# A change to a kernel

A Trainium2 kernel in Tile for eight cores. Each change is traced through the code before it is run; then its result is given, and at the end why.

## The inputs

From the reference program:

~~~python
D_MODEL = 1024
BATCH = 1
SEQ = 256
DEPTH = 2
N_MIXERS = 2
N_CONV_LAYERS = (DEPTH + 1) // 2
N_ATTN_LAYERS = DEPTH // 2
D_FF = 2816
CONV_WIDTH = 31
DIFF_HEAD_DIM = 64
N_DIFF_HEADS = D_MODEL // (2 * DIFF_HEAD_DIM)
Q_BLOCK = 128
EPS = 1e-6
kernel_name = "hybrid_conformer_conv_diff_attn_macaron"
_drawn_inputs = setup_float32
def setup_float32(seed: int = 0) -> dict:
    key = jax.random.key(0)
    ks = jax.random.split(key, 24)
    D, F, W, H, d = D_MODEL, D_FF, CONV_WIDTH, N_DIFF_HEADS, DIFF_HEAD_DIM
    NC, NA = N_CONV_LAYERS, N_ATTN_LAYERS
    nrm = lambda k, shape, s: jax.random.normal(k, shape, jnp.float32) * s
    gain = lambda k, shape: 1.0 + nrm(k, shape, 0.02)
    return {
        "x": nrm(ks[0], (BATCH, SEQ, D), 1.0),
        "ffn_norm": gain(ks[1], (DEPTH, 2, D)),
        "ffn_w_in": nrm(ks[2], (DEPTH, 2, D, 2 * F), D ** -0.5),
        "ffn_w_out": nrm(ks[3], (DEPTH, 2, F, D), F ** -0.5),
        "mix_norm": gain(ks[4], (DEPTH, D)),
        "conv_w_in": nrm(ks[5], (NC, D, 2 * D), D ** -0.5),
        "conv_b_in": nrm(ks[6], (NC, 2 * D), 0.02),
        "conv_dw": nrm(ks[7], (NC, W, D), W ** -0.5),
        "conv_dw_b": nrm(ks[8], (NC, D), 0.02),
        "conv_ln_g": gain(ks[9], (NC, D)),
        "conv_ln_b": nrm(ks[10], (NC, D), 0.02),
        "conv_w_out": nrm(ks[11], (NC, D, D), D ** -0.5),
        "conv_b_out": nrm(ks[12], (NC, D), 0.02),
        "attn_w_qkv": nrm(ks[13], (NA, D, 3 * D), D ** -0.5),
        "attn_q_norm": gain(ks[14], (NA, d)),
        "attn_k_norm": gain(ks[15], (NA, d)),
        "attn_lq1": nrm(ks[16], (NA, d), 0.1),
        "attn_lk1": nrm(ks[17], (NA, d), 0.1),
        "attn_lq2": nrm(ks[18], (NA, d), 0.1),
        "attn_lk2": nrm(ks[19], (NA, d), 0.1),
        "attn_subln_g": gain(ks[20], (NA, 2 * d)),
        "attn_w_out": nrm(ks[21], (NA, D, D), D ** -0.5),
    }
def setup_float32(seed=0):
    import zlib
    import numpy as np
    out = dict(_drawn_inputs(seed))
    spreads = {}
    factors = {'ffn_norm': 3.373,
     'mix_norm': 2.917,
     'conv_b_in': 3.73,
     'conv_ln_g': 3.484,
     'conv_ln_b': 3.742,
     'attn_q_norm': 7.459,
     'attn_k_norm': 7.827,
     'attn_subln_g': 6.488}
    for name, (base, spread) in spreads.items():
        noise = np.random.default_rng([zlib.crc32(name.encode()), seed]).standard_normal(out[name].shape)
        drawn = base * np.exp(spread * noise) if base else spread * noise
        out[name] = __import__('jax').numpy.asarray(drawn.astype(out[name].dtype))
    for name, factor in factors.items():
        out[name] = (out[name] * factor).astype(out[name].dtype)
    return out
def setup_inputs():
    return {k: jnp.asarray(v).astype(jnp.bfloat16) for k, v in setup_float32(0).items()}
~~~

## The kernel

This version passes the check below. Parts that the changes do not touch are left out, as marked.

~~~python
import math
import numpy as np
import concourse.bass as bass
from concourse import mybir
BF = mybir.dt.bfloat16
F32 = mybir.dt.float32
F16 = mybir.dt.float16
ACTF = mybir.ActivationFunctionType
ALU = mybir.AluOpType
AX = mybir.AxisListType
EPS = 1e-6
D = 1024
# ... lines 13 to 49 left out
ORDER = []
class Task:
    __slots__ = ("eng", "dur", "fn", "deps", "name", "prio", "start", "end", "succ", "ready", "idx", "h", "banks", "new", "cols")
    def __init__(self, eng, dur, fn, deps, name, ready):
        self.eng, self.dur, self.fn, self.deps, self.name, self.ready = eng, dur, fn, deps, name, ready
        self.succ = []
        self.h = None
        self.banks = ()
        self.new = False
        self.cols = 0.0
class Sched:
    SAME = {"PE": 0.0, "DVE": 0.13, "ACT": 0.1, "POOL": 0.1, "DMA": 0.0, "SP": 0.0}
    def __init__(self):
        self.tasks = []
        self.bank = {}
        self.h = None
        self.uses = {}
    def lat(self, a, b):
# ... lines 68 to 74 stand in the diff
    def add(self, eng, dur, fn, deps=(), banks=(), name="", ready=0.0, new=False, cols=None):
        deps = [d for d in deps if d is not None]
        t = Task(eng, dur, fn, deps, name, ready)
        for b in banks:
            if b in self.bank:
                t.deps.append(self.bank[b])
            self.bank[b] = t
            self.uses.setdefault(b, []).append(t)
        t.h, t.banks, t.new = self.h, tuple(banks), new
        t.cols = (dur * 1950.0 if cols is None else cols) if eng == "PE" else 0.0
        t.idx = len(self.tasks)
        self.tasks.append(t)
        return t
    def listed(self):
        for t in self.tasks:
            for d in t.deps:
                d.succ.append(t)
# ... lines 92 to 99 left out
        free = {}
        order = []
# ... lines 102 to 118 left out
    def run(self):
        order = [self.tasks[i] for i in ORDER] if ORDER else self.listed()
        assert len(order) == len(self.tasks) == len(set(id(t) for t in order))
        free = {}
# ... lines 123 to 149 left out
def mm(n, c=1):
    return c * max(64, n) / 1950.0
def dv(n):
    return 0.07 + n / 960.0
def ac(n):
    return 0.1 + n / 1200.0
def kernel(tc, ins, outs):
    nc = tc.nc
    pid = nc.sync.partition_id()
# ... lines 159 to 162 left out
    wo = ins["ffn_w_out"][:, :, :, :].rearrange("a b f d -> (a b) f d")
    ET = mybir.EngineType
    with tc.sbuf_pool(name="sb", bufs=1) as sb, tc.psum_pool(name="ps", bufs=1) as ps, tc.manual_schedule(
        engines={ET.PE, ET.Activation, ET.DVE, ET.Pool, ET.SP}
    ):
        xr = [sb.tile([128, D], BF, name=f"xr{h}", tag=f"snd{h}", bufs=2) for h in range(2)]
        warm = sb.tile([128, 512], BF, name="warm")
        nc.vector.memset(warm[:], 0.0)
        cst = sb.tile([128, 144], BF, name="cst")
        ident = cst[:, 0:128]
        S16 = cst[:, 128:144]
        c64 = sb.tile([128, 256], BF, name="c64")
        S64 = c64[:].rearrange("p (c m) -> p c m", c=4)
        idh = sb.tile([128, 128], F16, name="idh")
        nc.sync.dma_start(out=xr[0][:], in_=x[0, 0:128, :])
        nc.scalar.dma_start(out=cst[:], in_=const_dram[:, 0:144])
        nc.sync.dma_start(out=xr[1][:], in_=x[0, 128:256, :])
        V1 = sb.tile([48, 128], BF, name="V1")
        nc.scalar.dma_start(out=V1[0:32, :], in_=ins["ffn_norm"][:, :, :].rearrange("a b (k p) -> (a b k) p", p=128))
        nc.scalar.dma_start(out=V1[32:48, :], in_=ins["mix_norm"][:, :].rearrange("a (k p) -> (a k) p", p=128))
        mhalf = sb.tile([128, 4], F32, name="mhalf")
# ... lines 184 to 200 stand in the diff
            nc.gpsimd.memset(qz[h][:], 0.0)
            for q in range(2):
                nc.gpsimd.memset(zx[h][q][:], 0.0)
        V3 = sb.tile([16, 128], BF, name="V3")
        nc.gpsimd.memset(V3[:], 0.0)
        w_in = [[None] * 8 for _ in range(4)]
        w_out = [[None] * 3 for _ in range(4)]
        def load_ffn(i, fine):
            step = 1 if fine else 2
            for k in range(0, 8, step):
                t = sb.tile([128, 2, step, F8], BF, name=f"win{i}_{k}")
                for g in range(2):
                    nc.sync.dma_start(out=t[:, g], in_=wi[:, i, k : k + step, g, bass.ds(pid * F8, F8)])
                for j in range(step):
                    w_in[i][k + j] = t[:, :, j]
            for j, (o, n) in enumerate(FK):
# ... lines 217 to 224 stand in the diff
        xo = sb.tile([16, 2, D], BF, name="xo")
        nc.sync.dma_start(out=xo[:], in_=x[0].rearrange("(h t) d -> t h d", h=2)[bass.ds(pid * 16, 16), :, :])
        nc.sync.dma_start(out=V3[0:1, :], in_=ins["conv_ln_g"][:, :])
        nc.sync.dma_start(out=V3[1:2, :], in_=ins["conv_ln_b"][:, :])
        nc.sync.dma_start(out=V3[2:10, :], in_=ins["conv_b_out"][:, :].rearrange("a (k p) -> (a k) p", p=128))
        dwb = sb.tile([1, 128], BF, name="dwb")
        nc.sync.dma_start(out=dwb[:], in_=ins["conv_dw_b"][:, :])
        cbias = sb.tile([128, 2, 128], BF, name="cbias")
        cb = ins["conv_b_in"][:, :].rearrange("a (g c) -> a g c", g=2)
        nc.sync.dma_start(out=cbias[:], in_=cb[:, :, bass.ds(pid * 128, 128)].broadcast_to([128, 2, 128]))
        ci = ins["conv_w_in"][:, :, :].rearrange("a (k p) (g f) -> p (a k) g f", p=128, g=2)
        wc = []
        for k in range(8):
            t = sb.tile([128, 2, 128], BF, name=f"wc{k}")
# ... lines 239 to 246 stand in the diff
        nc.gpsimd.memset(V4[:], 0.0)
        for c in range(2):
            nc.sync.dma_start(out=V4[0:1, c * 64 : c * 64 + 64], in_=ins["attn_q_norm"][:, :])
            nc.sync.dma_start(out=V4[1:2, c * 64 : c * 64 + 64], in_=ins["attn_k_norm"][:, :])
        nc.sync.dma_start(out=V4[2:3, :], in_=ins["attn_subln_g"][:, :])
        btab = sb.tile([128, 256], BF, name="btab")
        nc.sync.dma_start(out=btab[:], in_=bias_dram[bass.ds(pid, 1), :, :].rearrange("a p f -> (a p) f"))
        lamv = sb.tile([128, 4, 64], BF, name="lamv")
        for j, n in enumerate(["attn_lq1", "attn_lk1", "attn_lq2", "attn_lk2"]):
            nc.sync.dma_start(out=lamv[:, j], in_=ins[n][:, :].broadcast_to([128, 64]))
        qi = ins["attn_w_qkv"][:, :, :].rearrange("a (k p) (g f) -> p (a k) g f", p=128, g=3)
# ... lines 258 to 268 stand in the diff
        rcv = [[sb.tile([128, D], F16, name=f"rcv{i}_{h}") for h in range(2)] for i in range(NB)]
        xg = [[sb.tile([128, 16, 8], F16, name=f"xg{i}_{h}") for h in range(2)] for i in range(NB - 1)]
        gat = [[sb.tile([128, 8, 16, 8], F16, name=f"gat{i}_{h}") for h in range(2)] for i in range(NB - 1)]
        rs_s = [[sb.tile([16, 1], F32, name=f"rss{i}_{h}") for h in range(2)] for i in range(NB - 1)]
# ... lines 273 to 282 stand in the diff
            A = S.add
            T = {}
            W = {}
            def bank(name, b, shape, dt):
                t = ps.tile(shape, dt, name=name, tag=b, bufs=1)
                return t
            def fill(b, n):
                p = bank(f"fill{len(T)}", b, [128, 512], F32)
                T["fill", len(T)] = p
                for _ in range(n):
                    nc.tensor.matmul(p[:], warm[:, 0:128], warm[:], start=True, stop=True)
            S.fill = fill
            def bcast(dst, src, deps, dur, name, **kw):
                s = sems.pop(0)
                def go():
                    inc = cc.remote_dma_broadcast_einops(dst, src, remote_sem=s, **kw)
# ... lines 299 to 305 stand in the diff
            def c0():
                nc.vector.tensor_copy(idh[:], ident)
            t_idh = A("DVE", 0.15, c0, ready=2.6, name="idh")
            t_idf2 = A(
                "DVE", 0.15, lambda: nc.vector.tensor_scalar(out=idh2[:], in0=ident, scalar1=2.0, scalar2=None, op0=ALU.mult), [t_idh], ready=5, name="idh2"
            )
            def v1():
                p = bank("pv1", "y0", [128, 48], BF)
                T["pv1"] = p
                nc.tensor.transpose(p[:], V1[:], ident[0:48, 0:48])
            t = A("PE", 0.04, v1, banks=["y0"], ready=3.8, name="pv1", new=True)
            t_gT = A("DVE", 0.12, lambda: nc.vector.tensor_copy(gT[:].rearrange("p a b -> p (a b)"), T["pv1"][:]), [t], banks=["y0"], name="gT")
            t_f05g = A(
                "DVE", 0.12, lambda: nc.vector.tensor_scalar(out=f05g[:], in0=gT[:], scalar1=0.5, scalar2=None, op0=ALU.mult), [t_gT], ready=6, name="f05g"
            )
            xgT0 = [sb.tile([128, 8, 128], F16, name=f"xgT0_{h}") for h in range(2)]
            r0 = [sb.tile([128, 1], F32, name=f"r0_{h}") for h in range(2)]
            junk = sb.tile([128, D], BF, name="junk")
            t_x0 = [[None] * 8 for _ in range(2)]
            t_r = {}
            def px(h, c):
                S.h = h
                b = f"w{h}{c}"
                def go():
                    p = bank(f"px{h}_{c}", b, [128, 512], BF)
                    T[f"px{h}{c}"] = p
                    for k in range(4):
                        kk = c * 4 + k
                        nc.tensor.transpose(p[:, k * 128 : (k + 1) * 128], xr[h][:, kk * 128 : (kk + 1) * 128], ident)
                t = A("PE", 0.43, go, banks=[b], ready=3.1 + 0.8 * h, name=f"px{h}{c}", new=True)
                if h == 1 and c == 1:
                    def ev(k):
                        kk = 4 + k
# ... lines 339 to 341 left out
                else:
# ... lines 343 to 349 left out
                    t2 = A("DVE", 0.6, ev2, [t, t_gT], banks=[b], name=f"xe{h}{c}")
# ... lines 351 to 367 left out
                t_r[0, h] = A("POOL", 0.51, lambda: nc.gpsimd.tensor_tensor(out=r0[h][:], in0=ms[:], in1=mhalf[:, 0:1], op=ALU.pow), [b], name=f"r0{h}")
# ... lines 369 to 371 left out
            t_xres = [None, None]
            def split(h, src, f, t_src, banks, nm):
                hi = sb.tile([128, 128], F16, name=f"hi{nm}", tag=f"hi{h}", bufs=3)
                lo = sb.tile([128, 128], F16, name=f"lo{nm}", tag=f"lo{h}", bufs=3)
                a = A("DVE", 0.2, lambda: nc.vector.tensor_scalar(out=hi[:], in0=src(), scalar1=f, scalar2=None, op0=ALU.mult), t_src, banks=banks, name=f"hi{nm}")
                b = A(
                    "DVE",
                    0.2,
                    lambda: nc.vector.scalar_tensor_tensor(out=lo[:], in0=src(), scalar=f, in1=hi[:], op0=ALU.mult, op1=ALU.subtract),
# ... lines 381 to 385 left out
                t_xres[h] = b
            def load_res(h):
                S.h = h
                b = f"w{h}2"
                def go():
                    p = bank(f"pres{h}", b, [128, 128], BF)
                    T["pres", h] = p
                    for k in range(8):
# ... lines 394 to 403 stand in the diff
                    p = bank("p" + name, b, [128, n], BF)
                    T[name] = p
# ... lines 406 to 417 stand in the diff
                return gat[i - 1][h][:].rearrange("p r t k -> p (r t) k")[:, :, k]
# ... lines 419 to 437 stand in the diff
                    dst = sd[0][:, c * 512 : (c + 1) * 512]
                    if c == 0:
                        if scale is None:
                            nc.vector.tensor_copy(dst, py[0][:])
                        else:
                            nc.vector.tensor_scalar(out=dst, in0=py[0][:], scalar1=scale, scalar2=None, op0=ALU.mult)
                    else:
                        if scale is None:
                            nc.scalar.copy(dst, py[1][:])
                        else:
# ... lines 448 to 453 stand in the diff
                    cc.wait_inc(s, inc, acquire=[rcv[i][h][:]])
                t = A("POOL", 0.07, go, [e0, e1], name=f"a2a{i}_{h}.trig")
                return A("DMA", 0.73, None, [t], name=f"a2a{i}_{h}")
            def red(i, h, half, g, t_a2a, add=None, add_dep=None):
                S.h = h
                b = f"w{h}0"
                xhi, xlo = xres[h]
                t_in = t_xres[h]
                f = 0.5 if half else 1.0
                def pre():
                    p = bank(f"pr{i}_{h}", b, [128, 128], F32)
                    T["pr", i, h] = p
                    eye = idh2 if half else idh
                    nc.tensor.matmul(p[:], eye[:], xhi[:], start=True, stop=False)
                    nc.tensor.matmul(p[:], eye[:], xlo[:], start=False, stop=False)
                def mms():
                    p = T["pr", i, h]
                    for k in range(8):
                        nc.tensor.matmul(p[:, k * 16 : (k + 1) * 16], rcv[i][h][:, k * 128 : (k + 1) * 128], S16, start=False, stop=k == 7)
                a = A("PE", mm(128, 2), pre, [t_in, t_idf2], banks=[b], name=f"pre{i}_{h}", new=True)
                m = A("PE", 0.22, mms, [a, t_a2a], banks=[b], name=f"red{i}_{h}", cols=128)
                gv = f05g if half else gT
                def xgo():
                    nc.vector.tensor_tensor(
                        out=xg[i][h][:].rearrange("p t k -> p k t"),
                        in0=T["pr", i, h][:].rearrange("p (k t) -> p k t", k=8),
                        in1=gv[:, g, :].unsqueeze(2).broadcast_to([128, 8, 16]),
                        op=ALU.mult,
# ... lines 482 to 488 stand in the diff
                    lambda: nc.scalar.activation(sq[:].rearrange("p a b -> p (a b)"), T["pr", i, h][:], ACTF.Square, scale=f),
                    [e],
                    banks=[b],
                    name=f"sq{i}_{h}",
                )
                if add is None:
                    split(h, lambda: T["pr", i, h][:], f, [m], [b], f"{i}_{h}")
                else:
                    xb = sb.tile([128, 8, 16], F32, name=f"xb{h}")
                    def xbo():
                        nc.vector.scalar_tensor_tensor(
# ... lines 500 to 502 left out
                            in1=add.unsqueeze(2).broadcast_to([128, 8, 16]),
                            op0=ALU.mult,
                            op1=ALU.add,
                        )
                    x_ = A("DVE", 0.26, xbo, [m, add_dep], banks=[b], name=f"xb{i}_{h}")
                    split(h, lambda: xb[:].rearrange("p a b -> p (a b)"), 1.0, [x_], [], f"{i}_{h}")
                b1 = f"w{h}1"
# ... lines 510 to 518 stand in the diff
                    0.07,
                    lambda: nc.vector.tensor_scalar(out=ms[:], in0=T["pm", i, h][:], scalar1=EPS, scalar2=None, op0=ALU.add),
                    [m2],
                    banks=[b1],
                    name=f"ms{i}_{h}",
                )
                p_ = A("POOL", 0.51, lambda: nc.gpsimd.tensor_tensor(out=rs_s[i][h][:], in0=ms[:], in1=mhalf[0:16, 0:1], op=ALU.pow), [e2], name=f"rs{i}_{h}")
                t_r[i + 1, h] = bcast(rs_g[i][h][:], rs_s[i][h][:], [p_], 0.02, f"rsg{i}_{h}", repeat="R p f -> S (R p) f")
            def win(i, f, h, j, ks, ready=0.0):
                S.h = h
                b = f"w{h}{j}"
                o, n = FK[j]
                def go():
                    if ks[0] == 0:
                        T["pw", i, h, j] = bank(f"pw{i}_{h}_{j}", b, [128, 2, n], F32)
                    for k in ks:
                        nc.tensor.matmul(T["pw", i, h, j][:], lhs(i, h, k), w_in[f][k][:, :, o : o + n], start=k == 0, stop=k == 7)
                deps = [t_x0[h][k] for k in ks] if i == 0 else [t_gat[i, h]]
                return A("PE", mm(2 * n, len(ks)), go, deps, banks=[b], name=f"win{i}_{h}_{j}_{ks[0]}", ready=ready, new=ks[0] == 0)
            t_silu = {}
            def fpost(i, f, h, j, dep):
# ... lines 540 to 568 left out
                if j == 1:
                    e = A("ACT", 0.2, lambda: nc.scalar.copy(hT[:], T["pt", i, h, j][:]), [t], banks=[b], name=f"hT{i}_{h}_{j}")
                else:
                    e = A("DVE", 0.16, lambda: nc.vector.tensor_copy(hT[:], T["pt", i, h, j][:]), [t], banks=[b], name=f"hT{i}_{h}_{j}")
                return (e, lambda: hT[:], w_out[f][j])
            def ffn(i, f):
                out = []
                if i == 0:
                    last = {}
                    for k in range(8):
                        for h in range(2):
                            for j in range(3):
                                last[h, j] = win(i, f, h, j, [k], ready=(4.7, 5.8, 6.9, 8.0)[k // 2])
                    for h in range(2):
                        parts = [fpost(i, f, h, j, last[h, j]) for j in range(3)]
                        out.append(y_out(i, h, parts))
                    return out
                for h in range(2):
                    parts = []
                    for j in range(3):
# ... lines 589 to 595 stand in the diff
                vs = {}
                for h in range(2):
                    S.h = h
# ... lines 599 to 605 stand in the diff
                        for k in ks:
                            nc.tensor.matmul(T["pab", h][:], lhs(i, h, k), wc[k][:].rearrange("p a b -> p (a b)"), start=k == 0, stop=k == 7)
                    for ks in (list(range(0, 4)), list(range(4, 8))):
                        t = A("PE", mm(256, 4), lambda ks=ks, f=mm_ab: f(ks), [t_gat[i, h]], banks=[b0], name=f"ab{h}", new=ks[0] == 0)
                    def abo(g, h=h, ab=ab):
                        sl = slice(g * 128, g * 128 + 128)
                        nc.vector.scalar_tensor_tensor(out=ab[:, sl], in0=T["pab", h][:, sl], scalar=rvec(i, h)[:], in1=cbias[:, g], op0=ALU.mult, op1=ALU.add)
# ... lines 613 to 640 stand in the diff
                    A("ACT", 0.2, lambda h=h, vt=vt: nc.scalar.copy(vt[:], T["pc", h][:]), [t], banks=[b2], name=f"v{h}")
                    t_st = (t_st, S.tasks[-1])
                    vs[h] = (vt, t_st)
                res = []
                for h in range(2):
                    S.h = h
                    b0 = f"w{h}0"
# ... lines 648 to 651 left out
                    vn = sb.tile([128, 128], F16, name=f"vn{h}")
                    hc = sb.tile([128, 128], F16, name=f"hc{h}")
                    t = A("DVE", 0.28, lambda h=h, mv=mv: nc.vector.bn_aggr(mv[:], st_g[h][:].rearrange("p r f -> p (r f)")), [t_st[0]], name=f"mv{h}")
                    t = A("DVE", 0.07, lambda ve=ve, mv=mv: nc.vector.tensor_scalar(out=ve[:], in0=mv[:, 1:2], scalar1=EPS, scalar2=None, op0=ALU.add), [t], name=f"ve{h}")
                    t = A("POOL", 0.51, lambda rl=rl, ve=ve: nc.gpsimd.tensor_tensor(out=rl[:], in0=ve[:], in1=mhalf[:, 0:1], op=ALU.pow), [t], name=f"rl{h}")
                    t = A(
                        "DVE",
                        0.26,
                        lambda vn=vn, vt=vt, mv=mv, rl=rl: nc.vector.tensor_scalar(out=vn[:], in0=vt[:], scalar1=mv[:, 0:1], scalar2=rl[:], op0=ALU.subtract, op1=ALU.mult),
# ... lines 661 to 675 left out
            def prep_attn(t_v4):
# ... lines 677 to 679 left out
                R = 45.0
# ... lines 681 to 687 left out
                t_b = A("DVE", 0.07, lambda: nc.vector.tensor_scalar(out=gsub[:], in0=vT4[:, 2:3], scalar1=1.0 - LINIT, scalar2=None, op0=ALU.mult), [t_v4], name="gsub")
                t_c = A("DVE", 0.13, lambda: nc.vector.tensor_tensor(out=pr[:, 0], in0=lamv[:, 0], in1=lamv[:, 1], op=ALU.mult), ready=R, name="lam0")
                t_d = A("DVE", 0.13, lambda: nc.vector.tensor_tensor(out=pr[:, 1], in0=lamv[:, 2], in1=lamv[:, 3], op=ALU.mult), [t_c], name="lam1")
                t_e = A("DVE", 0.2, lambda: nc.vector.tensor_reduce(out=s2[:], in_=pr[:], axis=AX.X, op=ALU.add), [t_d], name="lams")
# ... lines 692 to 701 left out
            def attn(i, pa):
                t_gqk, t_gsub, t_expl, t_nlam = pa
                vv = [sb.tile([128, 128], F16, name=f"vv{h}") for h in range(2)]
                t_kT, t_vv, t_exp, res = [], [], [], []
                def one(h):
                    S.h = h
                    b0, b1, b2 = (f"w{h}{j}" for j in range(3))
                    r = rvec(i, h)
                    qk = sb.tile([128, 4, 64], F32, name=f"qk{h}", tag=f"w1k{h}")
                    sq = sb.tile([128, 4, 64], F32, name=f"qsq{h}")
# ... lines 712 to 730 left out
                    t = A("DVE", 0.26, lambda: nc.vector.tensor_scalar(out=vv[h][:], in0=T["pv", h][:], scalar1=r[:], scalar2=None, op0=ALU.mult), [t, t_r[i, h]], banks=[b1], name=f"vv{h}")
                    t_vv.append(t)
                    t = A("DVE", 0.34, lambda: nc.vector.tensor_reduce(out=s4[:], in_=sq[:], axis=AX.X, op=ALU.add), [t_sq], name=f"s4{h}")
                    t = A("DVE", 0.07, lambda: nc.vector.tensor_scalar(out=m4[:], in0=s4[:], scalar1=1.0 / 64, scalar2=EPS, op0=ALU.mult, op1=ALU.add), [t], name=f"m4{h}")
                    t = A("POOL", 0.98, lambda: nc.gpsimd.tensor_tensor(out=r4[:], in0=m4[:], in1=mhalf[:], op=ALU.pow), [t], name=f"r4{h}")
                    t = A("DVE", 0.34, lambda: nc.vector.tensor_tensor(out=qn[:], in0=qk[:], in1=r4[:].unsqueeze(2).broadcast_to([128, 4, 64]), op=ALU.mult), [t, t_qk], name=f"qn{h}")
# ... lines 737 to 745 left out
                    tz = []
                    for c in range(2):
                        sl = slice(c * 64, c * 64 + 64)
# ... lines 749 to 795 left out
                    t = A("DVE", 0.13, lambda: nc.vector.tensor_scalar(out=cc_[:], in0=rc[:], scalar1=sm[:, 0:1], scalar2=nlam[:], op0=ALU.mult, op1=ALU.mult), [t, t_nlam], name=f"cc{h}")
                    t_es = A("DVE", 0.13, lambda: nc.vector.tensor_scalar(out=es[:], in0=sm[:, 0:1], scalar1=sm[:, 0:1], scalar2=EPS, op0=ALU.mult, op1=ALU.mult), te, name=f"es{h}")
# ... lines 798 to 809 left out
                    t_aT = A("DVE", 0.06 + nk / 1900, lambda: nc.vector.tensor_copy(aT[:], T["pat", h][:]), [t], banks=[b1], name=f"aT{h}")
# ... lines 811 to 814 left out
                    def poo():
                        T["poo", h] = bank(f"poo{h}", b0, [128, 128], F32)
                        for b in range(h + 1):
                            nc.tensor.matmul(T["poo", h][:], aT[:, b * 128 : (b + 1) * 128], vv[b][:], start=b == 0, stop=b == h)
                    t2 = A("PE", mm(128, h + 1), poo, [t_aT] + t_vv, banks=[b0], name=f"poo{h}", new=True)
                    t = A("PE", mm(128, h + 1), po, [t_aT] + t_vv, banks=[b2], name=f"po{h}", new=True)
                    t_oT = A("DVE", 0.26, lambda: nc.vector.tensor_scalar(out=oT[:], in0=T["po", h][:], scalar1=gsub[:], scalar2=None, op0=ALU.mult), [t, t_gsub], banks=[b2], name=f"oT{h}")
# ... lines 822 to 824 left out
                    t = A("ACT", 0.25, lambda: nc.scalar.activation(junk[:, h * 128 : h * 128 + 128], T["poo", h][:], ACTF.Square, accum_out=so[:]), [t2], banks=[b0], name=f"so{h}")
                    t = A("DVE", 0.07, lambda: nc.vector.tensor_scalar(out=mo[:], in0=so[:], scalar1=1.0 / 128, scalar2=es[:], op0=ALU.mult, op1=ALU.add), [t, t_es], name=f"mo{h}")
                    t = A("POOL", 0.51, lambda: nc.gpsimd.tensor_tensor(out=ro[:], in0=mo[:], in1=mhalf[:, 0:1], op=ALU.pow), [t], name=f"ro{h}")
                    res.append(y_out(i, h, [(t_oT, lambda: oT[:], wao)], scale=ro[:], scale_dep=t))
                one(0)
                one(1)
                t_silu["warm"] = A("ACT", 1.4, lambda: nc.scalar.activation(actw[:, 1:2], mhalf[:, 0:1], ACTF.Silu), t_exp, name="siluload")
# ... lines 832 to 864 stand in the diff
            t_v3 = vec(V3, vT3, 16, "y1", 13.0, "vT3")
            for h in range(2):
                red(0, h, True, 4, ya[h], bout, t_v3)
            yb = conv(1, t_v3)
            for h in range(2):
# ... lines 870 to 876 left out
            t_v4 = vec(V4, vT4, 16, "y0", 40.0, "vT4")
# ... lines 878 to 884 left out
            order = S.run()
# ... lines 886 to 890 left out
~~~

## The check

Each version is built for the chip and then run in the instruction-level simulator with its race detector on. The run must end, and the outputs must be finite and agree with the reference within bounds. A version can fail by a data race, a semaphore race, a deadlock, NaN or inf, wrong values, a read of memory that it has not written, or a refusal by the build. The simulator fills memory that was never written with NaN and refuses most reads of bytes that still belong to an earlier tile. Tile gives a tile its slot at its first write; tiles of one tag take their slots in the order in which the code first writes them, while other ready work may be reordered; a deadlock over slots is found when the kernel is built.

## Change 1, to the kernel above

~~~diff
--- before.py
+++ after.py
@@ -68,7 +68,7 @@
         if a.eng == b.eng:
             return self.SAME[a.eng]
         if a.eng == "POOL" and b.eng == "DMA":
-            return 0.42
+            return 0.5
         if a.eng == "DMA":
             return 0.35
         return 0.17
@@ -184,17 +184,19 @@
         nc.gpsimd.memset(mhalf[:], -0.5)
         actw = sb.tile([128, 4], F32, name="actw")
         nc.scalar.activation(actw[:, 0:1], mhalf[:, 0:1], ACTF.Silu)
-        V2 = sb.tile([32, 128], BF, name="V2")
-        nc.gpsimd.memset(V2[:], 0.0)
-        nc.gpsimd.dma_start(out=V2[0:31, :], in_=ins["conv_dw"][0, :, :])
-        ones_s = sb.tile([128, 1], BF, name="ones_s")
+        V2 = sb.tile([32, 2, 2, 64], BF, name="V2")
+        nc.gpsimd.memset(V2[:].rearrange("p a b c -> p (a b c)"), 0.0)
+        for d in range(2):
+            nc.gpsimd.dma_start(out=V2[0:31, :, d, :], in_=ins["conv_dw"][0, :, :].rearrange("t (g c) -> t g c", g=2))
+        ones_s = sb.tile([128, 1], F32, name="ones_s")
         nc.gpsimd.memset(ones_s[:], 1.0 / D)
         onesr = sb.tile([1, 128], BF, name="onesr")
         nc.gpsimd.memset(onesr[:], 1.0)
         zrow = sb.tile([1, 256], BF, name="zrow")
         nc.gpsimd.memset(zrow[:], 0.0)
-        ubuf = sb.tile([128, 30 + 256], F16, name="ubuf")
-        nc.gpsimd.memset(ubuf[:, 0:30], 0.0)
+        ubuf = [sb.tile([128, 30 + 256], F16, name=f"ubuf{g}") for g in range(2)]
+        for g in range(2):
+            nc.gpsimd.memset(ubuf[g][:, 0:30], 0.0)
         qz = [sb.tile([128, 2, 128], F16, name=f"qz{h}") for h in range(2)]
         zx = [[sb.tile([128, 576], F16, name=f"zx{h}_{q}") for q in range(2)] for h in range(2)]
         for h in range(2):
@@ -217,8 +219,8 @@
                 t = sb.tile([n, D], BF, name=f"wout{i}_{j}")
                 w_out[i][j] = t
                 if fine:
-                    for c in range(2):
-                        nc.sync.dma_start(out=t[:, c * 512 : (c + 1) * 512], in_=wo[i, o : o + n, c * 512 : (c + 1) * 512])
+                    for c in range(4):
+                        nc.sync.dma_start(out=t[:, c * 256 : (c + 1) * 256], in_=wo[i, o : o + n, c * 256 : (c + 1) * 256])
                 else:
                     nc.sync.dma_start(out=t[:], in_=wo[i, o : o + n, :])
         load_ffn(0, False)
@@ -239,8 +241,8 @@
             nc.sync.dma_start(out=t[:], in_=ci[:, k, :, bass.ds(pid * 128, 128)])
             wc.append(t)
         wco = sb.tile([128, D], BF, name="wco")
-        for c in range(2):
-            nc.sync.dma_start(out=wco[:, c * 512 : c * 512 + 512], in_=ins["conv_w_out"][0, :, c * 512 : c * 512 + 512])
+        for c in range(4):
+            nc.sync.dma_start(out=wco[:, c * 256 : c * 256 + 256], in_=ins["conv_w_out"][0, :, c * 256 : c * 256 + 256])
         load_ffn(1, True)
         load_ffn(2, True)
         V4 = sb.tile([16, 128], BF, name="V4")
@@ -258,11 +260,12 @@
         wq = []
         for k in range(8):
             t = sb.tile([128, 3, 128], BF, name=f"wq{k}")
-            nc.sync.dma_start(out=t[:], in_=qi[:, k, :, bass.ds(pid * 128, 128)])
+            for r in range(2):
+                nc.sync.dma_start(out=t[r * 64 : r * 64 + 64], in_=qi[r * 64 : r * 64 + 64, k, :, bass.ds(pid * 128, 128)])
             wq.append(t)
         wao = sb.tile([128, D], BF, name="wao")
-        for c in range(2):
-            nc.sync.dma_start(out=wao[:, c * 512 : c * 512 + 512], in_=ins["attn_w_out"][0, :, c * 512 : c * 512 + 512])
+        for c in range(4):
+            nc.sync.dma_start(out=wao[:, c * 256 : c * 256 + 256], in_=ins["attn_w_out"][0, :, c * 256 : c * 256 + 256])
         load_ffn(3, True)
         nc.sync.dma_start(out=c64[:], in_=const_dram[:, 144:400])
         NB = 6
@@ -273,10 +276,11 @@
         rs_g = [[sb.tile([128, 1], F32, name=f"rsg{i}_{h}") for h in range(2)] for i in range(NB - 1)]
         st_s = [sb.tile([128, 6], F32, name=f"sts{h}") for h in range(2)]
         st_g = [sb.tile([128, 8, 6], F32, name=f"stg{h}") for h in range(2)]
-        fin_s = [sb.tile([64, 256], BF, name=f"fins{h}") for h in range(2)]
-        fin_g = [sb.tile([128, 4, 256], BF, name=f"fing{h}") for h in range(2)]
-        shared = [t[:] for r in rcv + gat + rs_g for t in r] + [t[:] for t in st_g + fin_g]
-        nsem = 2 * NB + 2 * (NB - 1) * 2 + 2 + 2
+        rcv2 = [sb.tile([128, 512], F16, name=f"rcvz{c}") for c in range(2)]
+        fin_s = [sb.tile([64, 256 if q == 0 else 128], BF, name=f"fins{q}") for q in range(3)]
+        fin_g = [sb.tile([128, 4, 256 if q == 0 else 128], BF, name=f"fing{q}") for q in range(3)]
+        shared = [t[:] for r in rcv + gat + rs_g for t in r] + [t[:] for t in st_g + fin_g + rcv2]
+        nsem = 2 * NB + 2 * (NB - 1) * 2 + 2 + 2 + 2
         with tc.collective(replica_groups=GROUPS, shared_outs=shared, sems=nsem) as cc:
             sems = list(cc.sems)
             S = Sched()
@@ -299,7 +303,7 @@
                     cc.wait_inc(s, inc, acquire=[dst])
                 t = A("POOL", 0.07, go, deps, name=name + ".trig")
                 return A("DMA", dur, None, [t], name=name)
-            A("PE", 2.3, lambda: fill("w12", 5), banks=["w12"], ready=0.5, name="warmup", new=True, cols=2560)
+            A("PE", 2.6, lambda: fill("w12", 6), banks=["w12"], ready=0.5, name="warmup", new=True, cols=3072)
             gT = sb.tile([128, 6, 8], F32, name="gT")
             f05g = sb.tile([128, 6, 8], F32, name="f05g")
             idh2 = sb.tile([128, 128], F16, name="idh2")
@@ -394,10 +398,11 @@
                         nc.tensor.transpose(p[:, k * 16 : k * 16 + 16], xo[:, h, k * 128 : (k + 1) * 128], ident[0:16, 0:16])
                 t = A("PE", 0.22, go, banks=[b], ready=11, name=f"pres{h}", new=True, cols=16)
                 split(h, lambda: T["pres", h][:], 1.0, [t], [b], f"i_{h}")
-            vT2 = sb.tile([128, 32], F32, name="vT2")
+            tap = sb.tile([128, 2, 16], F32, name="tap")
             vT3 = sb.tile([128, 16], F32, name="vT3")
             vT4 = sb.tile([128, 16], F32, name="vT4")
-            diag = sb.tile([128, 31, 128], BF, name="diag")
+            diag = sb.tile([128, 2, 16, 64], BF, name="diag")
+            i64 = sb.tile([128, 64], BF, name="i64")
             lng, lnb, bout = vT3[:, 0:1], vT3[:, 1:2], vT3[:, 2:10]
             def vec(V, vT, n, b, ready, name):
                 def go():
@@ -406,12 +411,26 @@
                     nc.tensor.transpose(p[:], V[:], ident[0:n, 0:n])
                 t = A("PE", 0.04, go, banks=[b], ready=ready, name="p" + name, new=True, cols=0)
                 return A("DVE", 0.12, lambda: nc.vector.tensor_copy(vT[:], T[name][:]), [t], banks=[b], name=name)
-            t_v2 = vec(V2, vT2, 32, "y1", 5.0, "vT2")
-            t_diag = []
-            for t0 in range(31):
-                def dg(t0=t0):
-                    nc.vector.tensor_scalar(out=diag[:, t0], in0=ident, scalar1=vT2[:, t0 : t0 + 1], scalar2=0.5, op0=ALU.mult, op1=ALU.mult)
-                t_diag.append(A("DVE", 0.165, dg, [t_v2], name=f"diag{t0}"))
+            def v2():
+                p = bank("pV2", "y1", [128, 2, 32], BF)
+                T["pV2"] = p
+                for g in range(2):
+                    nc.tensor.transpose(p[:, g], V2[:, g].rearrange("p a b -> p (a b)"), ident[0:32, 0:32])
+            def v2c(q):
+                sl = slice(q * 64, q * 64 + 64)
+                nc.vector.tensor_copy(tap[sl], T["pV2"][sl].rearrange("p g (j q) -> p g j q", q=2)[:, :, :, q])
+            t = A("PE", 0.08, v2, banks=["y1"], ready=5.0, name="pV2", new=True, cols=0)
+            t_tap = [A("DVE", 0.12, lambda q=q: v2c(q), [t], banks=["y1"], name=f"tap{q}") for q in range(2)]
+            t_i64 = [
+                A("DVE", 0.1, lambda q=q: nc.vector.tensor_copy(i64[q * 64 : q * 64 + 64, :], ident[q * 64 : q * 64 + 64, q * 64 : q * 64 + 64]), ready=4.0, name=f"i64{q}")
+                for q in range(2)
+            ]
+            t_diag = [[], []]
+            for g in range(2):
+                for j in range(16):
+                    def dg(g=g, j=j):
+                        nc.vector.tensor_scalar(out=diag[:, g, j], in0=i64[:], scalar1=tap[:, g, j : j + 1], scalar2=0.5, op0=ALU.mult, op1=ALU.mult)
+                    t_diag[g].append(A("DVE", 0.1, dg, t_tap + t_i64, name=f"diag{g}_{j}"))
             def lhs(i, h, k):
                 if i == 0:
                     return xgT0[h][:, k, :]
@@ -419,19 +438,20 @@
             def rvec(i, h):
                 return r0[h] if i == 0 else rs_g[i - 1][h]
             t_gat = {}
-            def y_out(i, h, parts, scale=None, scale_dep=None):
+            def y_out(i, h, parts, scale=None, scale_dep=None, two=False):
                 S.h = h
                 sd = {}
                 py = {}
                 n = len(parts)
                 mt = {}
-                for j, (dep, lf, rhs) in enumerate(parts):
-                    for c in range(2):
-                        def go(j=j, c=c, lf=lf, rhs=rhs):
-                            if j == 0:
-                                py[c] = bank(f"py{i}_{h}_{c}", f"y{c}", [128, 512], F32)
-                            nc.tensor.matmul(py[c][:], lf(), rhs[:, c * 512 : (c + 1) * 512], start=j == 0, stop=j == n - 1)
-                        mt[c] = A("PE", mm(512), go, [dep], banks=[f"y{c}"], name=f"wout{i}_{h}_{j}{c}", new=j == 0)
+                order = [(j, c) for c in range(2) for j in range(n)] if two else [(j, c) for j in range(n) for c in range(2)]
+                for j, c in order:
+                    dep, lf, rhs = parts[j]
+                    def go(j=j, c=c, lf=lf, rhs=rhs):
+                        if j == 0:
+                            py[c] = bank(f"py{i}_{h}_{c}", f"y{c}", [128, 512], F32)
+                        nc.tensor.matmul(py[c][:], lf(), rhs[:, c * 512 : (c + 1) * 512], start=j == 0, stop=j == n - 1)
+                    mt[c] = A("PE", mm(512), go, [dep], banks=[f"y{c}"], name=f"wout{i}_{h}_{j}{c}", new=j == 0)
                 def ev(c):
                     if not sd:
                         sd[0] = sb.tile([128, D], F16, name=f"snd{i}_{h}", tag=f"snd{h}", bufs=2)
@@ -448,6 +468,15 @@
                             nc.scalar.activation(dst, py[1][:], ACTF.Copy, scale=scale)
                 e0 = A("DVE", 0.6, lambda: ev(0), [mt[0], scale_dep], banks=["y0"], name=f"yev{i}_{h}0")
                 e1 = A("ACT", 0.5, lambda: ev(1), [mt[1], scale_dep], banks=["y1"], name=f"yev{i}_{h}1")
+                if two:
+                    res = []
+                    for c, e in enumerate((e0, e1)):
+                        def go2(c=c, s=sems.pop(0)):
+                            inc = cc.remote_dma_broadcast_einops(rcv2[c][:], sd[0][:, c * 512 : (c + 1) * 512], remote_sem=s, rearrange="R (S p) f -> S (R p) f")
+                            cc.wait_inc(s, inc, acquire=[rcv2[c][:]])
+                        t = A("POOL", 0.07, go2, [e], name=f"a2a{i}_{h}{c}.trig")
+                        res.append(A("DMA", 0.37, None, [t], name=f"a2a{i}_{h}{c}"))
+                    return res
                 s = sems.pop(0)
                 def go():
                     inc = cc.remote_dma_broadcast_einops(rcv[i][h][:], sd[0][:], remote_sem=s, rearrange="R (S p) f -> S (R p) f")
@@ -482,7 +511,8 @@
                     )
                 e = A("DVE", 0.2, xgo, [m, t_gT, t_f05g], banks=[b], name=f"xg{i}_{h}")
                 t_gat[i + 1, h] = bcast(gat[i][h][:], xg[i][h][:], [e], 0.73, f"gat{i}_{h}", repeat="R p a b -> S p R a b")
-                sq = sb.tile([128, 8, 16], BF, name=f"sq{i}_{h}", tag=f"sq{h}", bufs=2)
+                sq = sb.tile([128, 8, 16], F32, name=f"sq{i}_{h}", tag=f"sq{h}", bufs=2)
+                sr = sb.tile([128, 16], F32, name=f"sr{i}_{h}", tag=f"sr{h}", bufs=2)
                 s_ = A(
                     "ACT",
                     0.2,
@@ -510,9 +540,9 @@
                 def msm():
                     p = bank(f"pm{i}_{h}", b1, [16, 1], F32)
                     T["pm", i, h] = p
-                    for k in range(8):
-                        nc.tensor.matmul(p[:], sq[:, k, :], ones_s[:], start=k == 0, stop=k == 7)
-                m2 = A("PE", 0.18, msm, [s_], banks=[b1], name=f"msm{i}_{h}", new=True, cols=0)
+                    nc.tensor.matmul(p[:], sr[:], ones_s[:], start=True, stop=True)
+                s2_ = A("DVE", 0.2, lambda: nc.vector.tensor_reduce(out=sr[:], in_=sq[:].rearrange("p k t -> p t k"), axis=AX.X, op=ALU.add), [s_], name=f"sr{i}_{h}")
+                m2 = A("PE", 0.08, msm, [s2_], banks=[b1], name=f"msm{i}_{h}", new=True, cols=0)
                 ms = sb.tile([16, 1], F32, name=f"ms{i}_{h}")
                 e2 = A(
                     "DVE",
@@ -589,7 +619,7 @@
                         for ks in (range(0, 4), range(4, 8)):
                             t = win(i, f, h, j, list(ks))
                         parts.append(fpost(i, f, h, j, t))
-                    out.append(y_out(i, h, parts))
+                    out.append(y_out(i, h, parts, two=i == NB - 1 and h == 1))
                 return out
             def conv(i, t_v3):
                 t_u = []
@@ -599,7 +629,7 @@
                     b0, b1, b2 = (f"w{h}{j}" for j in range(3))
                     ab = sb.tile([128, 256], F32, name=f"ab{h}", tag=f"w1k{h}")
                     th = sb.tile([128, 128], F32, name=f"th{h}", tag=f"th{h}")
-                    u = sb.tile([128, 128], F16, name=f"u{h}")
+                    u = sb.tile([128, 2, 2, 64], F16, name=f"u{h}")
                     def mm_ab(ks, h=h, b0=b0):
                         if ks[0] == 0:
                             T["pab", h] = bank(f"pab{h}", b0, [128, 256], F32)
@@ -613,28 +643,59 @@
                     tb = A("DVE", 0.26, lambda f=abo: f(1), [t, t_r[i, h]], banks=[b0], name=f"abo{h}b")
                     ta = A("DVE", 0.26, lambda f=abo: f(0), [t, t_r[i, h]], banks=[b0], name=f"abo{h}a")
                     t2 = A("ACT", 0.2, lambda th=th, ab=ab: nc.scalar.activation(th[:], ab[:, 128:256], ACTF.Tanh, scale=0.5), [tb], name=f"th{h}")
-                    t = A(
-                        "DVE",
-                        0.2,
-                        lambda u=u, th=th, ab=ab: nc.vector.scalar_tensor_tensor(out=u[:], in0=th[:], scalar=1.0, in1=ab[:, 0:128], op0=ALU.add, op1=ALU.mult),
-                        [t2, ta],
-                        name=f"u{h}",
-                    )
-                    def tru(h=h, u=u, b1=b1):
-                        p = bank(f"put{h}", b1, [128, 128], F16)
-                        T["put", h] = p
-                        nc.tensor.transpose(p[:], u[:], idh[:])
-                    t = A("PE", 0.06, tru, [t], banks=[b1], name=f"tru{h}", new=True)
-                    t = A("DVE", 0.15, lambda h=h: nc.vector.tensor_copy(ubuf[:, 30 + h * 128 : 30 + (h + 1) * 128], T["put", h][:]), [t], banks=[b1], name=f"ub{h}")
-                    t_u.append(t)
-                    def cv(ts, h=h, b2=b2):
-                        if ts[0] == 0:
+                    def uo(u=u, th=th, ab=ab):
+                        nc.vector.scalar_tensor_tensor(
+                            out=u[:],
+                            in0=th[:].rearrange("p (g c) -> p g c", g=2).unsqueeze(2).broadcast_to([128, 2, 2, 64]),
+                            scalar=1.0,
+                            in1=ab[:, 0:128].rearrange("p (g c) -> p g c", g=2).unsqueeze(2).broadcast_to([128, 2, 2, 64]),
+                            op0=ALU.add,
+                            op1=ALU.mult,
+                        )
+                    t = A("DVE", 0.35, uo, [t2, ta], name=f"u{h}")
+                    t_us = []
+                    for g in range(2):
+                        def tru(h=h, u=u, g=g, b=(b1, b0)[g]):
+                            p = bank(f"put{h}_{g}", b, [128, 128], F16)
+                            T["put", h, g] = p
+                            nc.tensor.transpose(p[:], u[:, g].rearrange("p a b -> p (a b)"), idh[:])
+                        b = (b1, b0)[g]
+                        tt = A("PE", mm(128), tru, [t], banks=[b], name=f"tru{h}{g}", new=True)
+                        for q in range(2):
+                            def ue(h=h, g=g, q=q):
+                                sl = slice(q * 64, q * 64 + 64)
+                                dst = ubuf[g][sl, 30 - q + h * 128 : 30 - q + (h + 1) * 128]
+                                if g == 0:
+                                    nc.vector.tensor_copy(dst, T["put", h, g][sl, :])
+                                else:
+                                    nc.scalar.copy(dst, T["put", h, g][sl, :])
+                            t_us.append(A("ACT" if g else "DVE", 0.16 if g else 0.13, ue, [tt], banks=[b], name=f"ub{h}{g}{q}"))
+                    t_u.append(t_us)
+                    def cv(g, js, h=h, b2=b2):
+                        if g == 0 and js[0] == 0:
                             T["pc", h] = bank(f"pc{h}", b2, [128, 128], F32)
                             nc.tensor.matmul(T["pc", h][:], onesr[:], dwb[:], start=True, stop=False)
-                        for t in ts:
-                            nc.tensor.matmul(T["pc", h][:], ubuf[:, h * 128 + t : h * 128 + t + 128], diag[:, t], start=False, stop=t == 30)
-                    for ts in (list(range(0, 8)), list(range(8, 16)), list(range(16, 24)), list(range(24, 31))):
-                        t = A("PE", mm(128, len(ts)), lambda ts=ts, f=cv: f(ts), t_u + t_diag, banks=[b2], name=f"cv{h}", new=ts[0] == 0)
+                        for j in js:
+                            kk = 64 if j == 15 else 128
+                            nc.tensor.matmul(
+                                T["pc", h][:, g * 64 : g * 64 + 64],
+                                ubuf[g][0:kk, h * 128 + 2 * j : h * 128 + 2 * j + 128],
+                                diag[0:kk, g, j],
+                                start=False,
+                                stop=g == 1 and j == 15,
+                            )
+                    for g in range(2):
+                        for js in (list(range(0, 8)), list(range(8, 16))):
+                            dd = [x for tu in t_u for x in tu[2 * g : 2 * g + 2]]
+                            t = A(
+                                "PE",
+                                mm(64, 8) + (0.07 if g == 0 and js[0] == 0 else 0),
+                                lambda g=g, js=js, f=cv: f(g, js),
+                                dd + t_diag[g],
+                                banks=[b2],
+                                name=f"cv{h}{g}",
+                                new=g == 0 and js[0] == 0,
+                            )
                     vt = sb.tile([128, 128], F32, name=f"v{h}")
                     t_q = A("DVE", 0.2, lambda h=h: nc.vector.bn_stats(st_s[h][:], T["pc", h][:]), [t], banks=[b2], name=f"bn{h}")
                     t_st = bcast(st_g[h][:], st_s[h][:], [t_q], 0.02, f"stg{h}", repeat="R p f -> S p R f")
@@ -832,33 +893,46 @@
                 return res
             def final(i, h, t_a2a):
                 S.h = h
-                b = f"w{h}1"
                 tz = []
                 for q in range(2):
                     def zc(q=q, src=xres[h][q]):
-                        dst = zx[h][q][:].rearrange("p (c m) -> p c m", m=144)[:, :, 0:128].rearrange("p c (j n) -> p c j n", n=64)[:, :, :, 0:16]
-                        nc.vector.tensor_copy(dst, src[:].rearrange("p (c j t) -> p c j t", c=4, j=2))
-                    tz.append(A("DVE", 0.15, zc, [t_xres[h]], name=f"zx{h}{q}"))
-                def pre0():
-                    p = bank(f"pf{h}", b, [64, 256], F32)
-                    T["pf", h] = p
-                    nc.tensor.matmul(p[:], onesr[:, 0:64], zrow[:], start=True, stop=False)
-                def pre(k):
-                    p = T["pf", h]
-                    for q in range(2):
-                        nc.tensor.matmul(p[:, (k % 2) * 128 : (k % 2) * 128 + 128], zx[h][q][:, k * 64 : k * 64 + 64], idh2[:], start=False, stop=False)
-                a = A("PE", mm(256), pre0, banks=[b], name=f"fpre{h}", new=True, cols=0)
-                for k in range(8):
-                    a = A("PE", mm(128, 2), lambda k=k: pre(k), tz + [t_idf2, a], banks=[b], name=f"fpre{h}_{k}")
-                def mms():
-                    for c in range(4):
-                        nc.tensor.matmul(T["pf", h][:], S64[:, c], rcv[i][h][:, c * 256 : (c + 1) * 256], start=False, stop=c == 3)
-                m = A("PE", mm(256, 4), mms, [a, t_a2a], banks=[b], name=f"fred{h}")
-                e = A("DVE", 0.33, lambda: nc.vector.tensor_scalar(out=fin_s[h][:], in0=T["pf", h][:], scalar1=0.5, scalar2=None, op0=ALU.mult), [m], banks=[b], name=f"fev{h}")
-                t = bcast(fin_g[h][:], fin_s[h][:], [e], 0.73, f"fin{h}", repeat="R (c p) f -> S (R p) c f", sizes={"c": 4})
-                def st():
-                    nc.sync.dma_start(out=outs[0][0, h * 128 : (h + 1) * 128, :], in_=fin_g[h][:].rearrange("p c f -> p (c f)"))
-                A("SP", 0.1, st, [t], name=f"store{h}")
+                        if h == 0:
+                            v = zx[h][q][:].rearrange("p (c m) -> p c m", m=144)[:, :, 0:128].rearrange("p c (j n) -> p c j n", n=64)[:, :, :, 0:16]
+                            nc.vector.tensor_copy(v, src[:].rearrange("p (c j t) -> p c j t", c=4, j=2))
+                        else:
+                            for u in range(2):
+                                v = zx[h][q][:, u * 256 : u * 256 + 320].rearrange("p (c m) -> p c m", m=80)[:, :, 0:16]
+                                nc.vector.tensor_copy(v, src[:].rearrange("p (u c t) -> p u c t", u=2, c=4)[:, u])
+                    tz.append(A("DVE", 0.15 + 0.15 * h, zc, [t_xres[h]], name=f"zx{h}{q}"))
+                def part(q, b, ks, src, nn, dep):
+                    w = nn * 128
+                    def pre0():
+                        p = bank(f"pf{q}", b, [64, w], F32)
+                        T["pf", q] = p
+                        nc.tensor.matmul(p[:], onesr[:, 0:64], zrow[:, 0:w], start=True, stop=False)
+                    def pre(k):
+                        p = T["pf", q]
+                        o = (k % nn) * 128
+                        for e in range(2):
+                            nc.tensor.matmul(p[:, o : o + 128], zx[h][e][:, k * 64 : k * 64 + 64], idh2[:], start=False, stop=False)
+                    a = A("PE", mm(w), pre0, banks=[b], name=f"fpre{q}", new=True, cols=0)
+                    for k in ks:
+                        a = A("PE", mm(128, 2), lambda k=k: pre(k), tz + [t_idf2, a], banks=[b], name=f"fpre{q}_{k}")
+                    def mms():
+                        for c in range(4):
+                            nc.tensor.matmul(T["pf", q][:], S64[:, c], src[:, c * w : (c + 1) * w], start=False, stop=c == 3)
+                    m = A("PE", mm(w, 4), mms, [a, dep], banks=[b], name=f"fred{q}")
+                    e = A("DVE", dv(w), lambda: nc.vector.tensor_scalar(out=fin_s[q][:], in0=T["pf", q][:], scalar1=0.5, scalar2=None, op0=ALU.mult), [m], banks=[b], name=f"fev{q}")
+                    t = bcast(fin_g[q][:], fin_s[q][:], [e], 0.73 if nn == 2 else 0.37, f"fin{q}", repeat="R (c p) f -> S (R p) c f", sizes={"c": 4})
+                    def st():
+                        o = outs[0][0, h * 128 : (h + 1) * 128, ks[0] * 128 : (ks[-1] + 1) * 128]
+                        nc.sync.dma_start(out=o, in_=fin_g[q][:].rearrange("p c f -> p (c f)"))
+                    A("SP", 0.5, st, [t], name=f"store{q}")
+                if h == 0:
+                    part(0, "w01", list(range(8)), rcv[i][h], 2, t_a2a)
+                else:
+                    for u in range(2):
+                        part(1 + u, ("w11", "w12")[u], list(range(u * 4, u * 4 + 4)), rcv2[u], 1, t_a2a[u])
             ya = ffn(0, 0)
             load_res(0)
             load_res(1)
~~~

### Trace

**Step 1. Hunks in order.**
- `lat`: a planner constant.
- Setup: `V2` becomes [32,2,2,64] with two DMAs; `ones_s` becomes F32; `ubuf` becomes two tiles of [128,286] F16.
- `wout`, `wco`, `wq`, `wao`: loads cut into smaller pieces.
- `rcv2`, three `fin_s`/`fin_g`, `nsem` + 2.
- Warm-up: 6 matmuls in bank w12.
- `tap`, `i64`, and `diag` [128,2,16,64] replace `vT2` and the 31 diagonals (bank y1).
- `y_out` gains `two`, with half sends into `rcv2`.
- `red`: `sq` becomes F32, a DVE reduction goes into `sr`, then one F32 matmul.
- `conv`: `u` is duplicated, two transposes go to banks w{h}1 and w{h}0, and the taps are paired.
- `final`: h=1 is split into two parts in banks w11 and w12.

**Step 2. Tap table.** Does each partition get the right weight? `V2[0:31, :, d, :]` takes [31,2,64], the shape of the rearranged source. Row 31 stays zero from the memset. Transposing `V2[:, g]` gives partition d·64+c and column t. `tap[sl]` for q takes columns 2j+q of partitions q·64…, so tap[q·64+c, g, j] = w[2j+q, 64g+c]. For j=15, q=1 this is row 31, the memset zero. `i64` holds two stacked 64×64 identities. `dg` has `t_tap + t_i64` as deps. Its scalar is an F32 [128,1] pointer and its second scalar is an immediate. Both transposes come before both reads through the y1 chain. The tap is correct.

**Step 3. Shifted `ubuf`.** The write goes to columns `30 - q + h * 128`. For q=0, h=0 that is 30..157, and h=1 is 158..285. For q=1 it is 29..156 and 157..284. So column x of half q holds the old column x+q. The matmul reads columns h·128+2j onward: half q supplies tap 2j+q. Trip j=0, h=0 reads 0..127; the zeros come from the `[:, 0:30]` memset, whose column 29 in half 1 is overwritten later, an overlap Tile tracks.

Is the unwritten column 285 of half 1 read? For h=1, j=14 reads 156..283. For j=15 it reads 158..285, but `kk = 64 if j == 15` limits it to half 0, where 285 is written. Never-written bytes are not touched.

**Step 4. Overlap of the halves.** For h=0, j=14 reads up to 155 in both halves, and j=15 up to 157 in half 0. The h=1 writes start at 157 (half 1) and 158 (half 0). They are disjoint. `dd` takes `tu[2 * g : 2 * g + 2]`, which matches the append order g0q0, g0q1, g1q0, g1q1.

**Step 5. Accumulation in `pc`.** The bias matmul has `start=True` over all 128 columns, so the bits of all columns are set. Each later `[:, g*64 : g*64+64]` matmul has `start=False` and adds. The Trainium skill says a matmul without the first flag accumulates where the bit is set. The order g=0 then g=1 is held by the b2 chain. The final stop is at g=1, j=15. K=64 starts at partition 0 on both operands, overlapping the rows of the K=128 neighbours, so it forms no separate concurrent row tile.

**Step 6. Banks of the two transposes.** g=1 uses b0, which still holds `pab`. The readers `abo…b` then `abo…a` are on the b0 chain, and `tru{h}1` takes the last as a dep. Tanh and `uo` read SBUF `ab`. Outputs are F16, matching `u` and `idh`. The evacuations start at partitions 0 and 64 on both sides, and `banks=[b]` covers them.

**Step 7. Legality of `uo`.** Its inputs after `unsqueeze(2).broadcast_to` are [64,2],[0,2],[1,64] per partition: three free dims with a scalar immediate. The Trainium skill speaks of the plain tensor-tensor form having three 3-D patterns and no immediate. It does not say how many dims the scalar form takes. `xbo` prints only two free dims. No printed line or statement refuses three, so a doubt remains without a proven failure. Values: (tanh+1)·a is duplicated over d, as the shifted copies need.

**Step 8. Mean square.** `sq` is [128,8,16] F32, written by ACT. `sr` reduces the permuted view "p t k" over k into [128,16] F32, with dep `s_`. The matmul `sr` (K=128, M=16) by `ones_s` (N=1) has both operands F32 and writes [16,1]. The sum over 1024 channels times 1/D is unchanged. The b1 bank is taken at `msm`, and `ms` follows on its chain. With bufs=2, the `sq` slot of trip i is freed by the `sr` reduction of trip i−2, which does not depend on the new one. Other uses of `ones_s`, if any, are in lines left out.

**Step 9. Semaphores.** Need: all-to-alls 11 + 2 = 13, `gat` 10, `rsg` 10, `stg` 2, `fin` 3, total 38. Given: 12 + 20 + 6 = 38. In `go2`, `s=sems.pop(0)` is a default, so each half owns a distinct one; none is shared between two sends.

**Step 10. Half sends.** `go2` for c=0 depends on `e0` only and reads columns 0..511 of `sd[0]`; `e1` writes 512..1023. Each half's trigger depends on its own writer. Either `ev` may create the tile, and both run before their own trigger. `rcv[5][1]` stays in `shared` but has no sender and no reader now: `final` uses `rcv2[u]` for h=1. Whether an unused shared output matters is not stated anywhere.

**Step 11. `final`, h=1.** The residual block k = 4u+c lies at 256u + 80c, and the window at 64k = 256u + 64c, so it sits at row 16c. First: u=0, c=0 at 0. Middle: c=3 at 240, window 192..255, row 48. Last: u=1, c=3 at 496, window 448..511, row 48. Neighbouring blocks are 80 away, outside the window. The view ends at 576, the tile's width. The reduction puts `c * 128` of `rcv2[u]` at row block c; output column u·512 + 128c + f. The store slice `ks[0] * 128 : (ks[-1] + 1) * 128` is 0..511 then 512..1023, matching `fin_g` [128,4·128]. The factor 2 of `idh2` cancels with 0.5.

Part 2's bank w12 is last used by the h=1 FFN; the chain carries that dep because `final` is added after. For h=0 the old layout remains, in w01.

**Step 12. Loads and space.** `wq` halves cover partitions 0..63 and 64..127; four 256-column pieces cover 1024. `diag` shrinks from 7936 to 4096 bytes per partition, while `rcv2` (2048), the second `ubuf` (572), `V2`, `sq`, `sr`, `i64` and `tap` add about 3.8 KiB; growth is negligible.

**Step 13. Weighing.** No race, deadlock, unwritten read or wrong index was found. The riskiest new read is the shifted `ubuf`, closed by `kk = 64 if j == 15 else 128`. The residual doubt is a build refusal of `uo`'s three free dims, followed by the orphaned `rcv[5][1]`. The forecast is a pass.

Verdict before the run: it passes the check (chance of passing: 71 in 100).

### Result

The version was refused by the build.

~~~text
AssertionError: scalar_tensor_tensor: in0 lowers to [[128, 128], [64, 2], [0, 2], [1, 64]], which has 3 free dimensions of more than one element; the compiler back end takes at most two besides the partition dimension (contiguous dimensions merge: slice or rearrange the operand so that they do, or issue one scalar_tensor_tensor per outer index) (the compiler back end: "ScalarTensorTensor instruction requires 2D or 3D inputs")
~~~

## Trying a fix

Step 7 raised this doubt. The message's [64, 2], [0, 2], [1, 64] are g, the broadcast copy d and c of `th` in `uo`; the zero step prevents merging, and the limit is two. One instruction per d needs no broadcast and leaves `out` two free dimensions, so both copies survive.

~~~diff
--- before.py
+++ after.py
@@ -645,12 +645,13 @@
                     t2 = A("ACT", 0.2, lambda th=th, ab=ab: nc.scalar.activation(th[:], ab[:, 128:256], ACTF.Tanh, scale=0.5), [tb], name=f"th{h}")
                     def uo(u=u, th=th, ab=ab):
-                        nc.vector.scalar_tensor_tensor(
-                            out=u[:],
-                            in0=th[:].rearrange("p (g c) -> p g c", g=2).unsqueeze(2).broadcast_to([128, 2, 2, 64]),
-                            scalar=1.0,
-                            in1=ab[:, 0:128].rearrange("p (g c) -> p g c", g=2).unsqueeze(2).broadcast_to([128, 2, 2, 64]),
-                            op0=ALU.add,
-                            op1=ALU.mult,
-                        )
+                        for d in range(2):
+                            nc.vector.scalar_tensor_tensor(
+                                out=u[:, :, d, :],
+                                in0=th[:].rearrange("p (g c) -> p g c", g=2),
+                                scalar=1.0,
+                                in1=ab[:, 0:128].rearrange("p (g c) -> p g c", g=2),
+                                op0=ALU.add,
+                                op1=ALU.mult,
+                            )
                     t = A("DVE", 0.35, uo, [t2, ta], name=f"u{h}")
                     t_us = []
~~~

Each input is now 128 contiguous elements, and the output is two runs of 64 at a step of 128, so every operand stays within two free dimensions. The two writes fill all of `u` before the transposes, in the same task, with no new tile or semaphore. What remains is a second refusal that this one hid; the unused `rcv[5][1]` in `shared` is the likeliest place. A pass is expected. Chance of passing: 80 in 100.

The patched version passed the check.

The run confirms the cause and shows no second refusal; `rcv[5][1]` left in `shared` did not stop it. It proves no hunk alone, and the patched version was not run on a chip. The patch cures the fault: both copies d are still written in one task before either transpose. It gives up the single instruction, two now filling `u`, and no overlap or other part of the change. No other printed place needs mending.

## Why change 1 failed

The rule that decides the case comes from the build's message: `scalar_tensor_tensor` takes at most two free dimensions of more than one element besides the partition dimension, counted after contiguous ones merge. `in1`, cut from `ab[:, 0:128]` in the same way, broke it too. Before the change, `u`, `th` and `ab[:, 0:128]` were plain rows of 128 elements, one free dimension each, which protected these lines.

On a chip. The build refuses this version, so no program exists and nothing reaches a chip.

The trace in hindsight. Step 7 reached the right line and counted correctly, but left the count as a doubt, and Step 13 ranked it below a pass. The forecast of a pass in effect assumed that an instruction carrying a scalar plus two tensors can describe three free dimensions. The printed code gave a weak hint against that, which Step 7 noted: `xbo`, another `scalar_tensor_tensor` with a broadcast input, is printed with only `[128, 8, 16]`. The `u` instruction that the change removed used plain 2-D operands. The form that Step 7 cited has three 3-D patterns and no immediate, which suggests that patterns and scalars compete for room in an instruction.

The semaphore recount in Step 9 holds: 13 + 10 + 10 + 2 + 3 = 38, and 12 + 20 + 6 = 38. The patched version adds no send, so that count stands.

Two details elsewhere in the trace are wrong, though neither changes its conclusion. Step 11 says that neighbouring blocks are 80 away. That holds within one u, but the block at 240 (u=0, c=3) and the block at 256 (u=1, c=0) are only 16 apart. They stay out of each other's windows because those windows are 192..255 and 256..319.

Step 12's 3.8 KiB is too low. By the printed shapes the tiles it names add more than 4 KiB per partition, and it leaves out `u`, whose two tiles grow by 256 bytes each. Against the 3840 bytes saved on `diag`, the net growth is still only about 1 KiB.

To carry over. When a change gives an input of `scalar_tensor_tensor` a new view, such as a broadcast through an axis inserted between two others, write out its [step, count] list after merging: more than two free dimensions of more than one element is a build refusal. A view whose dimensions merge, or one instruction per outer index or per copy, avoids it.
